# Filler matmuls on the TensorEngine across the whole kernel to hold its clock up, with the banks for the experts' scatter made the same for both direct pairs

A Trainium2 kernel in raw Bass, reviewed for correctness before it was run.

## The reference

~~~python
import jax, jax.numpy as jnp
from jax import lax
import numpy as np
D_MODEL = 1024
BATCH = 1
SEQ = 128
DEPTH = 2
DEC_BATCH = 1
DEC_SEQ = 256
PAST_LEN = 128
GRID_W = 64
EPS = 1e-6
CONV_CH = 512
CONV_WIDTH = 31
N_Q_HEADS = 8
N_KV_HEADS = 2
Q_PER_KV = N_Q_HEADS // N_KV_HEADS
HEAD_DIM = 128
Q_BLOCK = 128
ROPE_THETA = 10000.0
ATTN_WIDTH = N_Q_HEADS * HEAD_DIM
KV_WIDTH = N_KV_HEADS * HEAD_DIM
IN0_WIDTH = 2 * CONV_CH + ATTN_WIDTH + 2 * KV_WIDTH
OUT0_WIDTH = CONV_CH + ATTN_WIDTH
SPLIT0 = [CONV_CH, 2 * CONV_CH, 2 * CONV_CH + ATTN_WIDTH, 2 * CONV_CH + ATTN_WIDTH + KV_WIDTH]
RET_HEADS = 8
RET_DK = 128
RET_DV = 256
RET_CHUNK = 128
RET_QK_WIDTH = RET_HEADS * RET_DK
RET_V_WIDTH = RET_HEADS * RET_DV
IN1_WIDTH = 2 * RET_QK_WIDTH + 3 * RET_V_WIDTH
SPLIT1 = [RET_QK_WIDTH, 2 * RET_QK_WIDTH, 2 * RET_QK_WIDTH + RET_V_WIDTH, 2 * RET_QK_WIDTH + 2 * RET_V_WIDTH]
N_GROUPS = 4
EXPERTS_PER_GROUP = 4
N_EXPERTS = N_GROUPS * EXPERTS_PER_GROUP
EXPERT_FF = 512
TOP_K = 2
kernel_name = 'hybrid_diffusion_conv_gqa_retention_hmoe_step'
def rmsnorm(x, g):
    xf = x.astype(jnp.float32)
    y = xf * lax.rsqrt(jnp.mean(xf * xf, axis=-1, keepdims=True) + EPS)
    return (y * g.astype(jnp.float32)).astype(x.dtype)
def layernorm(x, g, b):
    xf = x.astype(jnp.float32)
    mu = jnp.mean(xf, axis=-1, keepdims=True)
    var = jnp.mean(jnp.square(xf - mu), axis=-1, keepdims=True)
    y = (xf - mu) * lax.rsqrt(var + EPS)
    return (y * g.astype(jnp.float32) + b.astype(jnp.float32)).astype(x.dtype)
def grid_rope_tables(n_tokens, dim):
    rows = n_tokens // GRID_W
    t = jnp.arange(rows * GRID_W)
    pos = jnp.stack([t // GRID_W, t % GRID_W]).astype(jnp.float32)
    n_freq = dim // 4
    freqs = ROPE_THETA ** (-jnp.arange(n_freq, dtype=jnp.float32) / n_freq)
    ang = pos[:, :, None] * freqs
    return jnp.cos(ang), jnp.sin(ang)
def apply_grid_rope(x, cos, sin):
    dim = x.shape[-1]
    half, quarter = dim // 2, dim // 4
    xf = x.astype(jnp.float32)
    def rot(xa, c, s):
        x1, x2 = xa[..., :quarter], xa[..., quarter:]
        return jnp.concatenate([x1 * c - x2 * s, x1 * s + x2 * c], axis=-1)
    out = jnp.concatenate([rot(xf[..., :half], cos[0], sin[0]), rot(xf[..., half:], cos[1], sin[1])], axis=-1)
    return out.astype(x.dtype)
def block_attention(q, k, v):
    B, H, G, T, hd = q.shape
    nb = T // Q_BLOCK
    kf, vf = k.astype(jnp.float32), v.astype(jnp.float32)
    qb = jnp.moveaxis(q.reshape(B, H, G, nb, Q_BLOCK, hd), 3, 0)
    scale = hd ** -0.5
    def attend(qi):
        s = jnp.einsum('bhgqd,bhkd->bhgqk', qi.astype(jnp.float32), kf) * scale
        p = jax.nn.softmax(s, axis=-1)
        return jnp.einsum('bhgqk,bhkd->bhgqd', p, vf)
    o = lax.map(attend, qb)
    return jnp.moveaxis(o, 0, 3).reshape(B, H, G, T, hd).astype(q.dtype)
def mix_attn_conv(h, rope, ctx_kv, in_w, conv_w, conv_b, conv_norm_g, conv_norm_b, q_norm_g, k_norm_g, out_w):
    B, T, _ = h.shape
    a_val, a_gate, q, k, v = jnp.split(h @ in_w, SPLIT0, axis=-1)
    a = a_val * jax.nn.sigmoid(a_gate)
    a = lax.conv_general_dilated(a, conv_w[:, None, :], (1,), [(CONV_WIDTH // 2, CONV_WIDTH // 2)],
                                 dimension_numbers=('NWC', 'WIO', 'NWC'), feature_group_count=CONV_CH) + conv_b
    a = jax.nn.silu(layernorm(a, conv_norm_g, conv_norm_b))
    q = rmsnorm(q.reshape(B, T, N_Q_HEADS, HEAD_DIM), q_norm_g).transpose(0, 2, 1, 3)
    k = rmsnorm(k.reshape(B, T, N_KV_HEADS, HEAD_DIM), k_norm_g).transpose(0, 2, 1, 3)
    v = v.reshape(B, T, N_KV_HEADS, HEAD_DIM).transpose(0, 2, 1, 3)
    if rope is not None:
        q = apply_grid_rope(q, *rope)
        k = apply_grid_rope(k, *rope)
    keys, vals = k, v
    if ctx_kv is not None:
        keys = jnp.concatenate([ctx_kv[0].astype(k.dtype), k], axis=2)
        vals = jnp.concatenate([ctx_kv[1].astype(v.dtype), v], axis=2)
    o = block_attention(q.reshape(B, N_KV_HEADS, Q_PER_KV, T, HEAD_DIM), keys, vals)
    o = o.reshape(B, N_Q_HEADS, T, HEAD_DIM).transpose(0, 2, 1, 3).reshape(B, T, ATTN_WIDTH)
    return jnp.concatenate([a, o], axis=-1) @ out_w, (k, v)
def retention_chunkwise(q, k, v, log_gamma, state0):
    B, H, T, dk = q.shape
    dv = v.shape[-1]
    C = RET_CHUNK
    n = T // C
    f32 = jnp.float32
    qc = jnp.moveaxis(q.astype(f32).reshape(B, H, n, C, dk), 2, 0)
    kc = jnp.moveaxis(k.astype(f32).reshape(B, H, n, C, dk), 2, 0)
    vc = jnp.moveaxis(v.astype(f32).reshape(B, H, n, C, dv), 2, 0)
    pos = jnp.arange(C, dtype=f32)
    diff = pos[:, None] - pos[None, :]
    lg = log_gamma.astype(f32)[:, None, None]
    intra = jnp.where(diff >= 0, jnp.exp(lg * jnp.maximum(diff, 0.0)), 0.0)
    q_dec = jnp.exp(lg[:, :, 0] * (pos + 1.0))[:, :, None]
    k_dec = jnp.exp(lg[:, :, 0] * (C - 1.0 - pos))[:, :, None]
    chunk_dec = jnp.exp(lg * C)
    def step(S, blk):
        qi, ki, vi = blk
        s = jnp.einsum('bhqd,bhkd->bhqk', qi, ki) * intra
        y = jnp.einsum('bhqk,bhke->bhqe', s, vi) + jnp.einsum('bhqd,bhde->bhqe', qi, S) * q_dec
        S = S * chunk_dec + jnp.einsum('bhkd,bhke->bhde', ki * k_dec, vi)
        return S, y
    S, y = lax.scan(step, state0.astype(f32), (qc, kc, vc))
    return jnp.moveaxis(y, 0, 2).reshape(B, H, T, dv), S
def head_rms(y):
    y = y * lax.rsqrt(jnp.mean(y * y, axis=-1, keepdims=True) + EPS)
    B, H, T, dv = y.shape
    return y.transpose(0, 2, 1, 3).reshape(B, T, H * dv)
def mix_retention(h, rope, states, in_w, decay_fwd, decay_bwd, out_w):
    B, T, _ = h.shape
    q, k, v, g_f, g_b = jnp.split(h @ in_w, SPLIT1, axis=-1)
    q = q.reshape(B, T, RET_HEADS, RET_DK).transpose(0, 2, 1, 3)
    k = k.reshape(B, T, RET_HEADS, RET_DK).transpose(0, 2, 1, 3)
    v = v.reshape(B, T, RET_HEADS, RET_DV).transpose(0, 2, 1, 3)
    if rope is not None:
        q = apply_grid_rope(q, *rope)
        k = apply_grid_rope(k, *rope)
    k = k * (RET_DK ** -0.5)
    log_gamma_f = -jnp.exp(decay_fwd.astype(jnp.float32))
    log_gamma_b = -jnp.exp(decay_bwd.astype(jnp.float32))
    if states is None:
        s0_f = jnp.zeros((B, RET_HEADS, RET_DK, RET_DV), jnp.float32)
        s0_b = s0_f
    else:
        s0_f, s0_b = states
    y_f, s_f = retention_chunkwise(q, k, v, log_gamma_f, s0_f)
    y_b, s_b = retention_chunkwise(jnp.flip(q, 2), jnp.flip(k, 2), jnp.flip(v, 2), log_gamma_b, s0_b)
    y_b = jnp.flip(y_b, 2)
    mixed = (jax.nn.silu(g_f.astype(jnp.float32)) * head_rms(y_f)
             + jax.nn.silu(g_b.astype(jnp.float32)) * head_rms(y_b))
    return mixed.astype(h.dtype) @ out_w, (s_f, s_b)
def hier_moe(h, grp_w, grp_b, rtr_w, rtr_b, w_gate, w_up, w_down):
    B, T, D = h.shape
    x = h.reshape(B * T, D)
    g_logits = (x @ grp_w + grp_b).astype(jnp.float32)
    g_prob = jax.nn.softmax(g_logits, axis=-1)
    g_idx = jnp.argmax(g_logits, axis=-1)
    g_w = jnp.take_along_axis(g_prob, g_idx[:, None], axis=-1)
    e_all = (jnp.einsum('nd,gde->nge', x, rtr_w) + rtr_b).astype(jnp.float32)
    e_logits = jnp.take_along_axis(e_all, g_idx[:, None, None], axis=1)[:, 0]
    top_v, top_i = lax.top_k(e_logits, TOP_K)
    top_w = jax.nn.softmax(top_v, axis=-1) * g_w
    expert_id = g_idx[:, None] * EXPERTS_PER_GROUP + top_i
    combine = jnp.sum(jax.nn.one_hot(expert_id, N_EXPERTS, dtype=jnp.float32) * top_w[..., None], axis=1)
    hidden = jax.nn.silu(jnp.einsum('nd,edf->nef', x, w_gate)) * jnp.einsum('nd,edf->nef', x, w_up)
    y = jnp.einsum('nef,efd->nd', hidden * combine[:, :, None].astype(hidden.dtype), w_down)
    return y.reshape(B, T, D)
def trunk_layer(x, cond, mod_w, mod_b, norm_mix_g, norm_ffn_g, moe_params, mixer_fn):
    mod = (jax.nn.silu(cond) @ mod_w + mod_b).reshape(cond.shape[0], 6, D_MODEL)
    shift_m, scale_m, gate_m, shift_f, scale_f, gate_f = [mod[:, i, None, :] for i in range(6)]
    h = rmsnorm(x, norm_mix_g) * (1.0 + scale_m) + shift_m
    out, ctx_tensors = mixer_fn(h)
    x = x + gate_m * out
    h = rmsnorm(x, norm_ffn_g) * (1.0 + scale_f) + shift_f
    x = x + gate_f * hier_moe(h, *moe_params)
    return x, ctx_tensors
def setup_inputs(seed: int = 0) -> dict:
    key = jax.random.key(seed)
    ks = iter(jax.random.split(key, 80))
    def nrm(shape, scale):
        return scale * jax.random.normal(next(ks), shape, jnp.float32)
    D = D_MODEL
    inp = {}
    inp['x_prompt'] = nrm((BATCH, SEQ, D), 1.0)
    inp['x_sample'] = nrm((DEC_BATCH, DEC_SEQ, D), 1.0)
    inp['cache_k0'] = nrm((DEC_BATCH, N_KV_HEADS, PAST_LEN, HEAD_DIM), 1.0)
    inp['cache_v0'] = nrm((DEC_BATCH, N_KV_HEADS, PAST_LEN, HEAD_DIM), 1.0)
    inp['state_ret_fwd1'] = nrm((DEC_BATCH, RET_HEADS, RET_DK, RET_DV), 0.1)
    inp['state_ret_bwd1'] = nrm((DEC_BATCH, RET_HEADS, RET_DK, RET_DV), 0.1)
    inp['c'] = nrm((DEC_BATCH, D), 1.0)
    inp['c_ctx'] = nrm((D,), 1.0)
    def moe(i):
        inp['moe_grp_w%d' % i] = nrm((D, N_GROUPS), D ** -0.5)
        inp['moe_grp_b%d' % i] = nrm((N_GROUPS,), 0.01)
        inp['moe_rtr_w%d' % i] = nrm((N_GROUPS, D, EXPERTS_PER_GROUP), D ** -0.5)
        inp['moe_rtr_b%d' % i] = nrm((N_GROUPS, EXPERTS_PER_GROUP), 0.01)
        inp['moe_w_gate%d' % i] = nrm((N_EXPERTS, D, EXPERT_FF), D ** -0.5)
        inp['moe_w_up%d' % i] = nrm((N_EXPERTS, D, EXPERT_FF), D ** -0.5)
        inp['moe_w_down%d' % i] = nrm((N_EXPERTS, EXPERT_FF, D), EXPERT_FF ** -0.5)
    inp['norm_mix_g0'] = 1.0 + nrm((D,), 0.05)
    inp['mod_w0'] = nrm((D, 6 * D), 0.5 * D ** -0.5)
    inp['mod_b0'] = nrm((6 * D,), 0.02)
    inp['in_w0'] = nrm((D, IN0_WIDTH), D ** -0.5)
    inp['conv_w0'] = nrm((CONV_WIDTH, CONV_CH), CONV_WIDTH ** -0.5)
    inp['conv_b0'] = nrm((CONV_CH,), 0.02)
    inp['conv_norm_g0'] = 1.0 + nrm((CONV_CH,), 0.05)
    inp['conv_norm_b0'] = nrm((CONV_CH,), 0.02)
    inp['q_norm_g0'] = 1.0 + nrm((HEAD_DIM,), 0.05)
    inp['k_norm_g0'] = 1.0 + nrm((HEAD_DIM,), 0.05)
    inp['out_w0'] = nrm((OUT0_WIDTH, D), OUT0_WIDTH ** -0.5)
    inp['norm_ffn_g0'] = 1.0 + nrm((D,), 0.05)
    moe(0)
    inp['norm_mix_g1'] = 1.0 + nrm((D,), 0.05)
    inp['mod_w1'] = nrm((D, 6 * D), 0.5 * D ** -0.5)
    inp['mod_b1'] = nrm((6 * D,), 0.02)
    inp['in_w1'] = nrm((D, IN1_WIDTH), D ** -0.5)
    base = jnp.log(-jnp.log1p(-(2.0 ** (-5.0 - jnp.arange(RET_HEADS, dtype=jnp.float32)))))
    inp['ret_decay_fwd1'] = base + nrm((RET_HEADS,), 0.05)
    inp['ret_decay_bwd1'] = base + nrm((RET_HEADS,), 0.05)
    inp['out_w1'] = nrm((RET_V_WIDTH, D), RET_V_WIDTH ** -0.5)
    inp['norm_ffn_g1'] = 1.0 + nrm((D,), 0.05)
    moe(1)
    inp['final_norm_g'] = 1.0 + nrm((D,), 0.05)
    return inp
def reference(x_prompt, x_sample, cache_k0, cache_v0, state_ret_fwd1, state_ret_bwd1, c, c_ctx,
              norm_mix_g0, mod_w0, mod_b0, in_w0, conv_w0, conv_b0, conv_norm_g0, conv_norm_b0,
              q_norm_g0, k_norm_g0, out_w0, norm_ffn_g0,
              moe_grp_w0, moe_grp_b0, moe_rtr_w0, moe_rtr_b0, moe_w_gate0, moe_w_up0, moe_w_down0,
              norm_mix_g1, mod_w1, mod_b1, in_w1, ret_decay_fwd1, ret_decay_bwd1, out_w1, norm_ffn_g1,
              moe_grp_w1, moe_grp_b1, moe_rtr_w1, moe_rtr_b1, moe_w_gate1, moe_w_up1, moe_w_down1,
              final_norm_g):
    n_lat = x_sample.shape[1]
    rope_attn = grid_rope_tables(n_lat, HEAD_DIM)
    rope_ret = grid_rope_tables(n_lat, RET_DK)
    layers = [
        dict(mod=(mod_w0, mod_b0), norms=(norm_mix_g0, norm_ffn_g0), mixer_fn=mix_attn_conv, rope=rope_attn,
             mixer=(in_w0, conv_w0, conv_b0, conv_norm_g0, conv_norm_b0, q_norm_g0, k_norm_g0, out_w0),
             moe=(moe_grp_w0, moe_grp_b0, moe_rtr_w0, moe_rtr_b0, moe_w_gate0, moe_w_up0, moe_w_down0),
             cache=(cache_k0, cache_v0)),
        dict(mod=(mod_w1, mod_b1), norms=(norm_mix_g1, norm_ffn_g1), mixer_fn=mix_retention, rope=rope_ret,
             mixer=(in_w1, ret_decay_fwd1, ret_decay_bwd1, out_w1),
             moe=(moe_grp_w1, moe_grp_b1, moe_rtr_w1, moe_rtr_b1, moe_w_gate1, moe_w_up1, moe_w_down1),
             cache=(state_ret_fwd1, state_ret_bwd1)),
    ]
    xp, xs = x_prompt, x_sample
    new_state = []
    for layer in range(DEPTH):
        p = layers[layer]
        mixer_fn, rope, mparams, cache = p['mixer_fn'], p['rope'], p['mixer'], p['cache']
        xp, ctx_tensors = trunk_layer(xp, c_ctx[None, :], p['mod'][0], p['mod'][1], p['norms'][0], p['norms'][1],
                                      p['moe'], lambda h: mixer_fn(h, None, None, *mparams))
        new_state.extend(ctx_tensors)
        xs, _ = trunk_layer(xs, c, p['mod'][0], p['mod'][1], p['norms'][0], p['norms'][1],
                            p['moe'], lambda h: mixer_fn(h, rope, cache, *mparams))
    y_prompt = rmsnorm(xp, final_norm_g)
    y_sample = rmsnorm(xs, final_norm_g)
    new_k0, new_v0, new_state_ret_fwd1, new_state_ret_bwd1 = new_state
    return (y_prompt, y_sample, new_k0, new_v0, new_state_ret_fwd1, new_state_ret_bwd1)
_drawn_inputs = setup_inputs
def setup_inputs(seed=0):
    import zlib
    import numpy as np
    out = dict(_drawn_inputs(seed))
    spreads = {}
    factors = {'cache_k0': 4.251,
     'cache_v0': 3.805,
     'conv_b0': 4.79,
     'conv_norm_g0': 4.287,
     'conv_norm_b0': 8.0,
     'q_norm_g0': 8.0,
     'norm_ffn_g0': 3.02,
     'moe_grp_b0': 8.0,
     'moe_rtr_b0': 8.0,
     'norm_ffn_g1': 3.443,
     'moe_grp_b1': 8.0,
     'moe_rtr_b1': 8.0}
    for name, (base, spread) in spreads.items():
        noise = np.random.default_rng([zlib.crc32(name.encode()), seed]).standard_normal(out[name].shape)
        drawn = base * np.exp(spread * noise) if base else spread * noise
        out[name] = __import__('jax').numpy.asarray(drawn.astype(out[name].dtype))
    for name, factor in factors.items():
        out[name] = (out[name] * factor).astype(out[name].dtype)
    return out
~~~

## The kernel before

This version passed the check below.

Parts that the change does not touch are left out, as marked.

~~~python
from contextlib import ExitStack
import numpy as np
import concourse.bass as bass
from concourse import mybir
F32 = mybir.dt.float32
I32 = mybir.dt.int32
U32 = mybir.dt.uint32
ALU = mybir.AluOpType
ACT = mybir.ActivationFunctionType
AX = mybir.AxisListType.X
P = 128
D = 1024
KD = D // P
TT = 3
NT = TT * P
SLOT = 4096
NRING = 6
NSLOT = 8
LOW = 9064
CONV = 512
CB = CONV // P
TAPS = 31
PAD = TAPS // 2
MODW, MODS = 2048, 4
CTX0 = PAD
LAT0 = PAD + P + PAD + PAD
APAD = LAT0 + 2 * P + PAD
CVN = APAD - 2 * PAD
TOKCOL = [CTX0 - PAD, LAT0 - PAD, LAT0 - PAD + P]
QH, KH, HD = 8, 2, 128
HQK = QH + KH
QPK = QH // KH
RH, DK, DV = 8, 128, 256
NG, EG, NE = 4, 4, 16
PAIRS = NE // 2
FF = 512
CAP = 64
OVC = CAP // 2
OVS = (NT - CAP) // OVC
MORE = 10
DIRECT = PAIRS - 2
BY_ROWS = (4, 5)
UROWS = 2 * OVC
YROWS = (DIRECT + MORE) * P
EPS = 1e-6
BIG = 1e30
C_ID, C_SEL8, C_EPS, C_SEL4 = 0, 128, 136, 138
C_EARLY = 142
C_ONE, C_IOTA, C_UPPER = 142, 270, 334
C_DF, C_DB, C_MF, C_MB = 462, 590, 718, 846
C_COS, C_SIN = 974, 1230
C_POS, C_SEL20 = 1486, 1490
C_TOK, C_E64, C_STEP, C_LAND, C_TRI = 1510, 1513, 1529, 1539, 1559
C_DESC, C_EARLIER = 1623, 1627
C_ALL = 1643
V_MODB, V_NG, V_COND = 0, 96, 128
V_EARLY = 144
V_CB, V_CNG, V_CNB, V_CW = 144, 148, 152, 156
V_RW, V_RB, V_DEC, V_QKG = 280, 600, 640, 656
V_ALL = 912
STEP_CHUNK = {"q": 0, "k": 2, "v": 4, "f": 8, "b": 12}
# ... lines 62 to 80 left out
RET = plan_retention()
MODS_BEHIND = [[(0, 4)], [(0, 5)], [(0, 6), (0, 7)], [(0, 8)], [(0, 9), (0, 10)], [(0, 11)], [(1, 0), (1, 1)], [(1, 2)], [(1, 3)]]
MODS_BEHIND = [[("mod", l, c) for l, c in m] for m in MODS_BEHIND]
MODS_ATTENTION = [("mod", 1, c) for c in range(MODS, 3 * MODS)]
PRE_TAPS, QK_TAPS = 7, 4
# ... lines 86 to 96 left out
TAP_ORDER = plan_taps()
STREAM, PLACE = [], []
MOE_SLOTS = ((2, 3, 6, 7, 4, 0, 5, 1), (4, 6, 2, 0, 5, 7, 3, 1))
APART = NSLOT
LANDING = 6 * DIRECT - 2
TERMS, SUMS = 1, 2
HALF = 256
# ... lines 104 to 138 left out
INDEX = {key: i for i, key in enumerate(STREAM)}
USES = [sum(PLACE[j] == PLACE[i] for j in range(i)) for i in range(len(STREAM))]
BEFORE = [max([j for j in range(i) if PLACE[j] == PLACE[i]], default=None) for i in range(len(STREAM))]
JOBS = {}
for _c, _k in ((0, CB), (1, CB), (2, TT), (3, TT), (4, TT)):
    for _t in range(_k):
        JOBS[(0, _c, _t)] = len(JOBS) + 1
for _kind, _s, _t in RET:
    if _kind == "job":
        JOBS[(1, _s, _t)] = len(JOBS) + 1
JOBS0 = 2 * CB + 3 * TT
MOD_COLS = (5, 0)
FIRST_MOD, FIRST_COLS = 6, 0
def mod_bank(g):
    return 6 + g % 2 if g < 4 else 1 + g % 2
FIRST_BANKS = ((1, 2, 3), (7, 4, 5))
GLU_BANK = ((6, 1, 2, 3), (0, 4, 5, 7))
SECOND_BANKS = ((5, 6), (3, 4), (7, 5))
BACK = ((0, 0), (1, 0), (0, 1), (2, 0), (1, 1), (2, 1))
BACK_BANK = ((2, 3, 4, 7, 5, 6), (2, 3, 4, 7, 0, 1))
FEW_BACK = ((1, 2), (2, 6), (0, 4))
STEPS = ((5, 4, 1), (9, 4, 5))
NORM_BANKS = {1: (6, 0, 2), 3: (6, 4, 2)}
BACK_TO_H = {1: (4, 6, 0), 3: (0, 4, 6)}
def turn_bank(s, t, half):
    if s in NORM_BANKS:
        return NORM_BANKS[s][t] + half
    if s == 0:
        return FIRST_BANKS[half][t]
    return SECOND_BANKS[t][half]
def sel_count(l, p):
    return sum(BY_ROWS[:l]) + p + 1
def rows_count(l, p):
    return sum(PAIRS - n for n in BY_ROWS[:l]) + p - BY_ROWS[l] + 1
def rows_buffer(l, p):
# ... lines 174 to 180 left out
PLAIN = ("q0",)
STEPS1 = [st for kind, st, t in RET if kind == "job" and t == 0 and st not in PLAIN]
PAIR_NO = {st: n for n, st in enumerate(STEPS1)}
# ... lines 184 to 188 left out
JOB_EVENTS = [e for e in RET if e[0] == "job"]
OUT_EVENTS = [e for e in RET if e[0] == "out"]
SHARED = [use for e in RET for use in bank_uses(e)]
ROPES = [e for e in JOB_EVENTS if e[1][0] in "qk" and e[2] > 0]
UNTIL = {e: n for n, e in enumerate(SHARED)}
COPIED = [e for e in JOB_EVENTS if e[2] == 0 or e[1] in PLAIN or (e[1][0] in "fb" and e[2] == 2)]
COPY_NO = {e: n + 1 for n, e in enumerate(COPIED)}
OUT_NO = {e: n + 1 for n, e in enumerate(OUT_EVENTS)}
ROPE_NO = {e: n + 1 for n, e in enumerate(ROPES)}
ROPED = {e: sum(r in RET[:RET.index(e)] for r in ROPES) for e in OUT_EVENTS}
LAST_JOB = JOBS[(1,) + JOB_EVENTS[-1][1:]]
def backbone_kernel(nc, x_in, cst, par, fgain, cache_k, cache_v, st_in, mod_w, in_w, out_w, w_gate,
                    w_up, w_down, y_out, new_k, new_v, st_out):
    with ExitStack() as ctx:
        def sb(name, shape, dt=F32):
            return ctx.enter_context(nc.sbuf_tensor(name, shape, dt))[:]
        def sem(name):
            return ctx.enter_context(nc.semaphore(name))
        PS = ctx.enter_context(nc.psum_tensor("PS", [P, 8, 512], F32))
        ring = sb("ring", [P, NRING * SLOT])
        x = sb("x", [P, TT, D])
        hT = sb("hT", [P, KD, NT])
        gate_row = sb("gate_row", [P, 2, D])
        C = sb("C", [P, C_ALL])
        V = sb("V", [P, V_ALL])
# ... lines 214 to 221 left out
        AREA = LOW + 2 * SLOT
        area = sb("area", [P, AREA])
        ident, ones = C[:, C_ID:C_ID + P], C[:, C_ONE:C_ONE + P]
        eps = C[:, C_EPS:C_EPS + 1]
        iota_cap = C[:, C_IOTA:C_IOTA + CAP]
# ... lines 227 to 231 left out
        def cutter(*areas):
            left = [[a, 0, n] for a, n in areas]
            def take(*shape):
                n = int(np.prod(shape))
                a = next(a for a in left if a[1] + n <= a[2])
                v = a[0][:, a[1]:a[1] + n]
                a[1] += n
                if len(shape) == 1:
                    return v
                names = "abcd"[:len(shape)]
                return v.rearrange(f"p ({' '.join(names)}) -> p {' '.join(names)}", **dict(zip(names, shape)))
            return take
        hd = [nc.dram_tensor(f"hd{l}", [NT, D], F32).ap() for l in range(2)]
        yd = nc.dram_tensor("yd", [YROWS + OVS * UROWS, D], F32).ap()
# ... lines 246 to 257 left out
        diag_f = G.rearrange("p a b -> p (a b)").rearrange("p (c k j) -> p c k j", c=2, k=KD)
        hc = cutter((hT.rearrange("p a b -> p (a b)"), KD * NT))
        gT, gT_ov, y_ov = hc(KD, P), hc(KD, P), hc(D)
        over = y_ov[:, 0:TT * NE * OVS].rearrange("p (a b) -> p a b", b=OVS)
        more = y_ov[:, 512:512 + PAIRS * OVS].rearrange("p (a b) -> p a b", b=OVS)
        tri = y_ov[:, 640:640 + PAIRS * PAIRS].rearrange("p (a b) -> p a b", b=PAIRS)
        gT_few = gT_ov.rearrange("p a b -> p (a b)")[:, NT:NT + KD * UROWS].rearrange("p (a b) -> p a b", a=KD)
        selT = gT_ov.rearrange("p a b -> p (a b)")[:, 0:NT].rearrange("p (a b) -> p a b", a=TT)
        ygate = [ysb, y_ov]
        back = [slot(MOE_SLOTS[l][LANDING % NSLOT]).rearrange("p (a b) -> p a b", a=4) for l in range(2)]
# ... lines 268 to 384 left out
        def _(sp):
# ... lines 386 to 392 left out
            def kept(l, k):
# ... lines 394 to 409 left out
                elif l == 1 and k > 4:
                    sp.wait_ge(rB_mm, TT * RH)
                    sp.wait_ge(yr_sq, RH)
            sp.dma_start(V[:, 0:V_EARLY], par[:, 0:V_EARLY]).then_inc(par_loaded, 16)
            sp.dma_start(C[:, 0:C_EARLY], cst[:, 0:C_EARLY]).then_inc(par_loaded, 16)
            for t in range(TT):
                sp.dma_start(x[:, t, :], x_in[t * P:(t + 1) * P, :]).then_inc(x_loaded[t], 16)
            for i, (kind, l, c) in enumerate(STREAM):
                if i == 2:
# ... lines 419 to 439 left out
                            sp.dma_start(dst.rearrange("p a b -> p (a b)"), expert(l, c)[:, half * 2 * D:(half + 1) * 2 * D]
                                         ).then_inc(ring_loaded[APART], 16)
                        continue
                    if c <= NSLOT:
                        kept(l, PLACE[i])
                    free(i)
                    fill(i, expert(l, c))
            sp.wait_ge(expert_free[2], 4 * PAIRS - 2)
            sp.dma_start(fg, fgain).then_inc(fg_loaded, 16)
            for t in range(TT):
                sp.wait_ge(y_ready, t + 1)
                sp.dma_start(y_out[t * P:(t + 1) * P, :], h[:, t, :]).then_inc(y_stored, 16)
            sp.wait_ge(y_stored, 16 * TT)
        @block.tensor
        def _(pe):
            def first_modulation(h, part):
                i = INDEX[("mod", 0, 2 * h + part)]
                arrived(pe, i)
                if h and part == 0:
                    pe.wait_ge(mod_copied, 1)
                w = slot(PLACE[i]).rearrange("p (k b n) -> p k b n", k=4, b=2)
                for kk in range(4):
                    for b in range(2):
                        j = 2 * b + kk % 2
                        mm = pe.matmul(PS[32 * j:32 * j + 32, FIRST_MOD, :], cond[:, 4 * part + kk, :], w[:, kk, b, :],
                                       start=part == 0 and kk < 2, stop=part == 1 and kk >= 2)
                mm.then_inc(mod_mm, 1)
            def first_columns(h):
                pe.wait_ge(mod_copied, h + 1)
                for i in range(4):
                    o = 16 * h + 4 * i
                    mm = pe.matmul(PS[:, FIRST_COLS, o:o + 4], modrow[:, 1 - h, i * P:(i + 1) * P],
                                   C[:, C_SEL4:C_SEL4 + 4], start=True, stop=True)
                mm.then_inc(mod_col_mm, 1)
            def columns(l, g):
                pe.wait_ge(mod_copied, g + 2)
                for i in range(4):
                    o = ((g % 3) * 4 + i) * 8
                    mm = pe.matmul(PS[:, MOD_COLS[l], o:o + 8], modrow[:, g % 2, i * P:(i + 1) * P],
                                   C[:, C_SEL8:C_SEL8 + 8], start=True, stop=True)
                mm.then_inc(mod_col_mm, 1)
            def modulation(l, chunks):
# ... lines 482 to 486 left out
                        need(pe, mod_copied, g if g > 1 else 0)
                    for kk in range(2):
                        for j in range(4):
                            mm = pe.matmul(PS[32 * j:32 * j + 32, mod_bank(g), :], cond[:, 2 * part + kk, :],
                                           wslot(i)[:, kk, j * 512:j * 512 + 512], start=part == 0 and kk == 0,
                                           stop=part == MODS - 1 and kk == 1)
                    mm.then_inc(mod_mm, 1)
                    if part == 0 and c and (l, c) != (0, MODS):
                        columns(l, g - 1)
                if (l, chunks[-1]) == (1, 11):
                    columns(l, g)
            def norm_turn(s):
                for t in range(TT):
                    turn_tile(s, t)
                if s:
                    pe.wait_ge(hT_dve, TT * s + 2)
                    pe.wait_ge(hT_act, TT * s + 2)
                    back_to_h(s, 0)
                    pe.wait_ge(hT_dve, TT * s + 4)
                    pe.wait_ge(hT_act, TT * s + 4)
            def turn_tile(s, t):
                pe.wait_ge(xn_ready, TT * s + t + 1)
                for half in range(2):
                    if t == 2 and s == 2:
                        pe.wait_ge(hT_dve, TT * s + 2)
                    for i in range(4):
                        k = 4 * half + i
                        mm = pe.transpose(PS[:, turn_bank(s, t, half), i * P:(i + 1) * P], xn[:, t, k * P:(k + 1) * P], ident)
                    mm.then_inc(xnT_mm, 1)
            def back_to_h(s, t):
                for half in range(2):
                    for i in range(4):
                        mm = pe.transpose(PS[:, BACK_TO_H[s][t] + half, i * P:(i + 1) * P], hT[:, 4 * half + i, cols(t)], ident)
                    mm.then_inc(hback_mm, 1)
            def gate_rows(s, banks, chunks=range(2)):
                for c in chunks:
                    pe.wait_ge(diag_ready, 2 * s + c + 1)
                    for half in range(2):
                        pe.matmul(PS[:, banks[2 * c + half], :], ones,
                                  diags[s][:, c, 4 * half:4 * half + 4, :].rearrange("p a b -> p (a b)"),
                                  start=True, stop=True).then_inc(gate_mm, 1)
            def project(lhs, rhs, out, ks=range(KD)):
                for k in ks:
                    mm = pe.matmul(out, lhs(k), rhs(k), start=k == 0, stop=k == KD - 1)
                return mm
            def glu_part(c, b, ks=range(KD)):
                i = INDEX[("in", 0, c)]
                return project(lambda k: wslot(i)[:, k, b * P:(b + 1) * P], lambda k: hT[:, k, :], PS[:, GLU_BANK[c][b], 0:NT], ks)
            pe.wait_ge(cond_ready, 2)
            first_modulation(0, 0)
            norm_turn(0)
            first_modulation(0, 1)
            first_columns(0)
            pe.wait_ge(in_half, 16)
            pe.wait_ge(hT_dve, 2)
            pe.wait_ge(hT_act, 2)
            for b in (1, 2):
                glu_part(0, b, range(4))
            first_modulation(1, 0)
            first_modulation(1, 1)
            glu_part(0, 3, range(2))
            first_columns(1)
            glu_part(0, 3, range(2, 4))
            glu_part(0, 0, range(4))
            arrived(pe, INDEX[("in", 0, 0)])
            pe.wait_ge(hT_dve, 4)
            pe.wait_ge(hT_act, 4)
            for b in range(CB):
                glu_part(0, b, range(4, KD)).then_inc(proj_mm, 1)
# ... lines 556 to 558 left out
            for n in range(3 * TT):
# ... lines 560 to 563 left out
                else:
                    pe.wait_ge(qk_copied, n - 2)
                project(lambda k: hT[:, k, cols(n % TT)], lambda k: wslot(i)[:, k, :], PS[:, n % 3, :]).then_inc(proj_mm, 1)
                if n == 0:
                    pe.wait_ge(sig_done, CB)
# ... lines 569 to 578 left out
            for n in range(3 * TT):
# ... lines 580 to 585 left out
                for i, hd in enumerate(heads):
                    mm = pe.transpose(PS[:, n % 3, i * P:(i + 1) * P], qk[:, t, hd, :], ident)
                if c == 2 and t == 0:
                    for i in range(KH):
                        mm = pe.transpose(PS[:, n % 3, (KH + i) * P:(KH + i + 1) * P], kc[:, i, :], ident)
                mm.then_inc(qkT_mm, 1)
            pe.wait_ge(glu_done, CB)
            pe.wait_ge(gate_copied, 4)
            pe.wait_ge(qkT_copied, 3 * TT)
            for u in range(TT * QH + 3):
                if u < TT * QH:
# ... lines 597 to 600 left out
                    pe.matmul(PS[:, 3 + u % 2, 0:n], qT[:, hd, cols(t)], keys.rearrange("p a b -> p (a b)"),
                              start=True, stop=True).then_inc(s_mm, 1)
                    if u % 3 == 0:
                        modulation(1, [MODS + u // 3])
                if 2 <= u < TT * QH + 2:
# ... lines 606 to 608 left out
                    for i in range(1 if w < QH else 3):
                        mm = pe.transpose(PS[:, 5 + w % 2, i * P:(i + 1) * P], pr[:, w % 3, i * P:(i + 1) * P], ident)
                    mm.then_inc(prT_mm, 1)
                if u >= 3:
# ... lines 613 to 628 left out
            def conv_tokens(t):
                if t == 2:
                    pe.wait_ge(z_ready, 1)
                for b in range(CB):
                    mm = pe.transpose(PS[:, 6 + t % 2, b * P:(b + 1) * P], cv[:, b, TOKCOL[t]:TOKCOL[t] + P], ident)
                mm.then_inc(ln_mm, 1)
            def conv_back(t):
# ... lines 636 to 638 left out
                for b in range(CB):
                    mm = pe.transpose(PS[:, (7, 6, 7)[t], b * P:(b + 1) * P], z[:, t, b * P:(b + 1) * P], ident)
                mm.then_inc(zT_mm, 1)
            def out0(n):
# ... lines 643 to 665 left out
            def experts(l):
                s = 2 * l + 1
                norm_turn(s)
                for kk in range(2):
                    for j in range(4):
                        o = V_RW + 160 * l + 20 * (4 * kk + j)
                        mm = pe.matmul(PS[32 * j:32 * j + 32, 3, 0:NT], V[:, o:o + 32], hT[:, 4 * kk + j, :],
                                       start=kk == 0, stop=kk == 1)
                mm.then_inc(router_part, 1)
                pe.wait_ge(router_copied, l + 1)
                for t in range(TT):
                    mm = pe.matmul(PS[:, 2, 20 * t:20 * t + 20], parts[:, t, :], C[:, C_SEL20:C_SEL20 + 20],
                                   start=True, stop=True)
                mm.then_inc(router_mm, 1)
                back_to_h(s, 1)
                back_to_h(s, 2)
                pe.wait_ge(mem_ready, l + 1)
                for v in range(TT + 1):
                    mm = pe.matmul(PS[:, 3, 0:64], ones if v else C[:, C_UPPER:C_UPPER + P],
                                   mem7[:, TT - v:TT - v + 4, :].rearrange("p a b -> p (a b)"), start=v == 0, stop=v == TT)
                mm.then_inc(rank_mm, 1)
                pe.wait_ge(h_copied, 6 * l + 6)
                base = PAIRS * l
                def here(c):
                    i = INDEX[("moe", l, c)]
                    arrived(pe, i)
                    if PLACE[i] == APART:
                        return [[v.rearrange("p a b -> p (a b)")[:, 512 * k:512 * k + 512] for k in range(4)] for v in (gate_row, G)]
                    w, n = wslot(i), 2 if c % 6 >= 4 else 4
                    return [[w[:, n * e + k, :] for k in range(n)] for e in range(2)]
                def token_rows(p):
                    pe.wait_ge(early_ready, rows_count(l, p))
# ... lines 698 to 701 left out
                def turn_tokens(p, half):
                    pe.wait_ge(g_loaded[rows_buffer(l, p)], rows_landed(l, p))
                    for i in range(4):
                        k = 4 * half + i
                        mm = pe.transpose(PS[:, 2 + half, i * P:(i + 1) * P], G[:, rows_buffer(l, p), k * P:(k + 1) * P], ident)
                    mm.then_inc(gath_mm, 1)
                def next_tokens(p, half):
# ... lines 709 to 714 left out
                def up(j, p, half_mm):
                    W = [[], []]
                    for half in range(2):
# ... lines 718 to 726 left out
                        W = [W[e] + w[e] for e in range(2)]
                    return mm, W
                def hid_turn():
                    for i in range(4):
                        mm = pe.transpose(PS[:, 4, i * P:(i + 1) * P], hid[:, i * P:(i + 1) * P], ident)
                    return mm
                def down(p):
                    W = [[], []]
                    for part in range(2):
# ... lines 736 to 746 left out
                        W = [W[e] + w[e] for e in range(2)]
                    return W
                def gather(half, pick):
                    for i in range(4):
                        k = 4 * half + i
                        for t in range(TT):
                            mm = pe.matmul(PS[:, 2 + half, i * P:(i + 1) * P], h[:, t, k * P:(k + 1) * P],
                                           pick[:, t, :], start=t == 0, stop=t == TT - 1)
                    return mm
                def turn_picks(pick):
                    for t in range(TT):
                        mm = pe.transpose(PS[:, 7, t * P:(t + 1) * P], pick[:, t, :], ident)
                    return mm
                def scatter(p, n):
                    t, half = BACK[n]
                    return pe.matmul(PS[:, BACK_BANK[p - DIRECT][n], :], selT[:, t, :],
                                     ygate[cnd(t)][:, half * 512:half * 512 + 512], start=True, stop=True)
                def up_few(j, W):
                    for k in range(KD):
                        for half in range(2):
                            for e in range(2):
                                o = 64 * half + OVC * e
                                mm = pe.matmul(PS[o:o + OVC, j, 0:HALF], gT_few[:, k, OVC * e:OVC * e + OVC],
                                               W[e][k][:, half * HALF:half * HALF + HALF], start=k == 0, stop=k == KD - 1)
                    return mm
                def down_few(W):
                    for k in range(4):
                        for half in range(2):
                            for e in range(2):
                                o = 64 * half + OVC * e
                                mm = pe.matmul(PS[o:o + OVC, 5, :], hidT[:, k % 2, 64 * (k // 2) + OVC * e:64 * (k // 2) + OVC * e + OVC],
                                               W[e][k][:, half * 512:half * 512 + 512], start=k == 0, stop=k == 3)
                    return mm
                def unit(p, a, b, c, e, W):
# ... lines 781 to 795 left out
                    for i in range(2):
                        mm = pe.transpose(PS[:, 4, i * P:(i + 1) * P], hid[:, i * P:(i + 1) * P], ident)
                    mm.then_inc(ov_pe, 1)
                    pe.wait_ge(ov_act, b + 3)
                    down_few(W[4:6]).then_inc(ov_pe, 1)
                    if p >= DIRECT:
                        for t, bank in FEW_BACK:
                            pe.wait_ge(ov_dve, c + (3 if t else 4))
                            for half in range(2):
                                q = slice(64 * half, 64 * half + UROWS)
                                mm = pe.matmul(PS[:, bank + half, :], selT[q, t, :], ygate[cnd(t)][q, 0:512],
                                               start=True, stop=True)
                            if t:
                                mm.then_inc(ov_pe, 1)
                        mm.then_inc(ov_pe, 1)
                def pair(p):
# ... lines 812 to 816 left out
                        pe.wait_ge(gate_copied, 4 * s + 4)
                    mm, W = up(0, p, gate_half)
                    mm.then_inc(egate_mm, 1)
                    mm, w = up(1, p, up_half)
                    mm.then_inc(eup_mm, 1)
                    W += w
                    next_tokens(p, 0)
                    if direct:
                        need(pe, x_added, 6 * d)
                        need(pe, ov_dve, c)
                        pe.wait_ge(selw_ready, d + 1)
                        turn_picks(sel).then_inc(selT_mm, 1)
                    if p == 0:
                        pe.wait_ge(counts_ready, l + 1)
                    n = pe.value_load(counts[0:1, p:p + 1], min_val=0, max_val=NT)
                    pe.wait_ge(hid_ready, g + 1)
                    hid_turn().then_inc(hidT_mm, 1)
                    next_tokens(p, 1)
                    if BY_ROWS[l] <= p + 3 < PAIRS:
                        token_rows(p + 3)
                    if p == 1:
                        gate_rows(s, (0, 1, 2, 3), [0])
                        pe.wait_ge(gath_copied, 2 * g + 4)
                        gate_rows(s, (0, 1, 2, 3), [1])
                    pe.wait_ge(hidT_copied, g + 1)
                    need(pe, y_copied, 2 * (DIRECT * l + min(p, DIRECT)))
                    need(pe, ov_act, b)
                    W += down(p)
                    if direct:
                        pe.wait_ge(selT_copied, d + 1)
                        if p == DIRECT:
# ... lines 848 to 865 left out
                                    with pe.If(n > v * OVC + u * OVC + CAP):
                                        unit(p, v * da + u * da + a, v * db + u * db + b, v * dc + u * dc + c, v + u + e, W)
                                    with pe.Else():
                                        pe.wait_ge(ov_pe, v * da + u * da + a)
                                        pe.sem_inc(ov_pe, da)
                                    pe.nop()
                            pe.nop()
                    pe.nop()
                pe.wait_ge(sel_ready, sel_count(l, 0))
                gather(0, sel).then_inc(gath_mm, 1)
                pe.wait_ge(counts_ready, l + 1)
                gather(1, sel).then_inc(gath_mm, 1)
                for p in range(PAIRS):
                    pair(p)
            experts(0)
            turn_tile(2, 0)
            turn_tile(2, 1)
            def out1(j, part, ks):
                i, t, half = INDEX[("out", 1, j)], part // 2, part % 2
                for k in ks:
                    mm = pe.matmul(PS[:, UNTIL[("out", j, part)] % 3, :], mixT[:, k, cols(t)],
                                   wslot(i)[:, k, half * 512:half * 512 + 512], start=k == 0, stop=k == 3)
                return mm
            def bank_free(n):
                if n >= 3:
                    kind, st, t = SHARED[n - 3]
                    if kind == "job":
                        pe.wait_ge(job_copied, COPY_NO[SHARED[n - 3]])
                    elif kind == "out":
                        pe.wait_ge(out_add, OUT_NO[SHARED[n - 3]])
                    elif t == 0:
# ... lines 897 to 903 left out
            for ev in RET:
# ... lines 905 to 908 left out
                if kind == "job" and ev not in UNTIL:
                    w, m = wslot(INDEX[("in", 1, a)]), PAIR_NO[a]
                    first, second, third = (UNTIL[("prod", a, i)] for i in range(3))
                    if b == 1:
                        bank_free(first)
                        product(first, 0, lambda k: hT[:, k, cols(1)], lambda k: w[:, k, 0:HALF])
                        product(first, 1, lambda k: hT[:, 4 + k, cols(1)], lambda k: w[:, 4 + k, 0:HALF]).then_inc(prod_mm, 1)
                        bank_free(second)
                        if m == 0:
# ... lines 918 to 922 left out
                    else:
                        pe.wait_ge(term_ready, 4 * m + 4)
                        product(second, 1, lambda k: hT[:, 4 + k, cols(2)], lambda k: term[:, 3, k, :]).then_inc(prod_mm, 1)
                        bank_free(third)
                        for j in range(2):
                            mm = product(third, j, lambda k: hsum[:, j, k, :], lambda k: term[:, j, k, :])
                        mm.then_inc(proj_mm, 1)
                elif kind == "job":
                    i = INDEX[("in", 1, a)]
                    arrived(pe, i)
                    if a == "q0":
# ... lines 934 to 938 left out
                        pe.wait_ge(hT_act, 2 * TT + 2 + b)
                    project(lambda k: hT[:, k, cols(b)], lambda k: wslot(i)[:, k, :], PS[:, n % 3, :]).then_inc(proj_mm, 1)
                elif kind == "out":
                    arrived(pe, INDEX[("out", 1, a)])
# ... lines 943 to 951 left out
                elif kind == "turn":
# ... lines 953 to 956 left out
                    for t in range(TT):
                        for j, src in enumerate((qtok, ktok)):
                            need(pe, turn_copied, 6 * a + 2 * t + j - 1 if t else 0)
                            for i in range(4):
                                mm = pe.transpose(PS[:, 3 + j, i * P:(i + 1) * P], src[:, t, i * P:(i + 1) * P], ident)
                            mm.then_inc(turn_mm, 1)
                elif kind == "A":
# ... lines 964 to 967 left out
                    for t in range(TT):
                        mm = pe.matmul(PS[:, 3, cols(t)], k1T[:, a % 4, cols(t)], q1T[:, a % 4, cols(t)],
                                       start=True, stop=True)
                    mm.then_inc(rA_mm, 1)
                    pe.wait_ge(kd_ready, a + 1)
                    pe.wait_ge(job_copied, COPY_NO[("job", f"v{a // 2}", 0)])
                    pe.wait_ge(sums_done, 6 * PAIR_NO[f"v{a // 2}"] + 6)
                    for i, t in enumerate((0, 0, 1, 2)):
                        mm = pe.matmul(PS[:, 4 + i // 2, (i % 2) * DV:(i % 2 + 1) * DV], kd[:, i, :], v[:, t, o:o + DV],
                                       start=True, stop=True)
                        if i % 2:
                            mm.then_inc(rA_mm, 1)
                elif kind == "B":
# ... lines 981 to 986 left out
                    for t in range(TT):
                        own, state = ((6, None), (7, 3), (4, 5))[t]
                        for d in range(2):
                            mm = pe.matmul(PS[:, own, d * DV:(d + 1) * DV], smask[:, d, t, :], v[:, t, o:o + DV],
                                           start=True, stop=True)
                        if t:
                            for d in range(2):
                                s0 = st0[:, a % 2, d, :] if t == 1 + d else st1[:, d, :]
                                mm = pe.matmul(PS[:, state, d * DV:(d + 1) * DV], q1T[:, a % 4, cols(t)], s0,
                                               start=True, stop=True)
                        mm.then_inc(rB_mm, 1)
                elif kind == "C":
# ... lines 999 to 1009 left out
        def _(act):
# ... lines 1011 to 1022 left out
            def norm_stats(s, t):
                if s and t == 0:
                    preload(ACT.Sqrt)
                if s == 0:
                    act.wait_ge(x_loaded[t], 16)
                else:
                    act.wait_ge(x_ready, TT * (s - 1) + t + 1)
# ... lines 1030 to 1078 left out
            act.sem_inc(ov_stored, 16)
            act.wait_ge(par_loaded, 32)
            act.wait_ge(cond_ready, 1)
            act.activation(cond[:, :, 0:2], V[:, V_COND:V_COND + 16].rearrange("p (k c) -> p k c", c=2),
# ... lines 1083 to 1091 left out
            for b in range(CB):
                act.wait_ge(proj_mm, JOBS[(0, 1, b)])
                act.activation(sig[:, b, :], PS[:, GLU_BANK[1][b], 0:NT], ACT.Sigmoid).then_inc(sig_done, 1)
            for n in range(3 * TT):
                c, t = n // TT, n % TT
# ... lines 1097 to 1167 left out
            def experts(l):
# ... lines 1169 to 1180 left out
                base = PAIRS * l
                def copy2(dst, bank):
                    for half in range(2):
                        a = act.activation(dst[:, half * 512:half * 512 + 512], PS[:, bank + half, :], ACT.Copy)
# ... lines 1185 to 1219 left out
                def pair(p):
# ... lines 1221 to 1243 left out
                    if direct:
                        act.wait_ge(selT_mm, d + 1)
                        act.activation(selT.rearrange("p a b -> p (a b)"), PS[:, 7, 0:NT], ACT.Copy).then_inc(selT_copied, 1)
                    act.wait_ge(hidT_mm, g + 1)
                    act.activation(hidT.rearrange("p a b -> p (a b)"), PS[:, 4, :], ACT.Copy).then_inc(hidT_copied, 1)
# ... lines 1249 to 1475 left out
        def _(dve):
# ... lines 1477 to 1558 left out
            def rope(a, b, src, heads, cos, sin):
# ... lines 1560 to 1568 left out
                return dve.tensor_tensor(src, a, b, ALU.add)
            dve.wait_ge(par_loaded, 32)
            first_norm()
            dve.wait_ge(pad_zero, 1)
# ... lines 1573 to 1677 left out
            def experts(l):
# ... lines 1679 to 1786 left out
                def back_to_x(t):
                    dve.wait_ge(y1_scaled, TT * l + t + 1)
                    dve.wait_ge(y2_back[t], 16 * (l + 1))
                    link(dve.scalar_tensor_tensor(y1[l][t], y2[l][t], there[:, 1, t:t + 1], y1[l][t], ALU.mult, ALU.add))
                    link(dve.tensor_tensor(y1[l][t], y1[l][t], gate_row[:, cnd(t), :], ALU.mult))
                    dve.tensor_tensor(x[:, t, :], x[:, t, :], y1[l][t], ALU.add).then_inc(combined, 1)
                    dve.wait_ge(combined, TT * l + t + 1)
                def gated():
                    for half in range(2):
                        for c in range(2):
                            yield half, c, dve.tensor_tensor(ygate[c][:, half * 512:half * 512 + 512], PS[:, 5 + half, :],
                                                             gate_row[:, c, half * 512:half * 512 + 512], ALU.mult)
                def add(p, n):
                    t, half = BACK[n]
                    c = slice(half * 512, half * 512 + 512)
                    return dve.tensor_tensor(x[:, t, c], x[:, t, c], PS[:, BACK_BANK[p - DIRECT][n], :], ALU.add)
                def pair(p):
                    g, direct, last = base + p, p >= DIRECT, p == PAIRS - 1
                    a, b, c, _, e = unit_counts(l, p)
                    d = 2 * l + p - DIRECT
                    da, db, dc = STEPS[direct]
                    n = dve.value_load(counts[0:1, p:p + 1], min_val=0, max_val=NT)
                    if BY_ROWS[l] <= p + 3 < PAIRS:
                        picks(p + 3, sel_ov).then_inc(early_ready, 1)
                    if p + 1 <= DIRECT:
                        dve.wait_ge(gath_mm, 2 * g + 2)
                        if p + 1 < BY_ROWS[l]:
                            picks(p + 1, sel).then_inc(sel_ready, 1)
                        elif p + 1 == DIRECT:
                            link(picks(p + 1, sel))
                            weighted(p + 1, sel).then_inc(selw_ready, 1)
# ... lines 1818 to 1843 left out
                    def unit(a, b, c):
# ... lines 1845 to 1850 left out
                        if direct:
                            dve.wait_ge(ov_pe, a + 6)
                            for k in (1, 0):
# ... lines 1854 to 1857 left out
                                i.then_inc(ov_dve, 1)
                            for n3, (t, bank) in enumerate(FEW_BACK):
                                dve.wait_ge(ov_pe, a + 7 + n3)
                                i = dve.tensor_tensor(x[:, t, :], x[:, t, :],
                                                      PS[:, bank:bank + 2, :].rearrange("p a b -> p (a b)"), ALU.add)
                            i.then_inc(ov_dve, 1)
                            dve.wait_ge(ov_dve, c + 5)
# ... lines 1865 to 2105 left out
def kernel(**inputs):
# ... lines 2107 to 2126 left out
    def given(name, v):
        arrays[name] = _np.ascontiguousarray(v)
        return nc.dram_tensor(name, v.shape, _mybir.dt.from_np(v.dtype), kind="ExternalInput").ap()
    def made(name, shape):
        return nc.dram_tensor(name, shape, _mybir.dt.from_np(_np.dtype("float32")), kind="ExternalOutput").ap()
# ... lines 2132 to 2160 left out
~~~

## The change

The TensorEngine idles at several points while it waits for weights, norms, routing or the gated product, and after an idle window its clock drops. A helper `keep_busy(bank, n, rhs)` issues short identity matmuls whose results nobody reads, into a PSUM bank that the next real work overwrites. It is placed at the start, around the first modulation columns, in the norms, before the rank matmuls, in the last expert pair and between the layers. `BACK_BANK` becomes one tuple for both direct pairs, so that bank 0 is free for the filler that follows the first layer's experts.

~~~diff
--- before.py
+++ after.py
@@ -154,9 +154,9 @@
 FIRST_BANKS = ((1, 2, 3), (7, 4, 5))
 GLU_BANK = ((6, 1, 2, 3), (0, 4, 5, 7))
 SECOND_BANKS = ((5, 6), (3, 4), (7, 5))
 BACK = ((0, 0), (1, 0), (0, 1), (2, 0), (1, 1), (2, 1))
-BACK_BANK = ((2, 3, 4, 7, 5, 6), (2, 3, 4, 7, 0, 1))
+BACK_BANK = (2, 3, 4, 7, 5, 6)
 FEW_BACK = ((1, 2), (2, 6), (0, 4))
 STEPS = ((5, 4, 1), (9, 4, 5))
 NORM_BANKS = {1: (6, 0, 2), 3: (6, 4, 2)}
 BACK_TO_H = {1: (4, 6, 0), 3: (0, 4, 6)}
@@ -451,8 +451,11 @@
                 sp.dma_start(y_out[t * P:(t + 1) * P, :], h[:, t, :]).then_inc(y_stored, 16)
             sp.wait_ge(y_stored, 16 * TT)
         @block.tensor
         def _(pe):
+            def keep_busy(bank, n, rhs):
+                for _ in range(n):
+                    pe.matmul(PS[:, bank, 0:rhs.shape[-1]], ident, rhs, start=True, stop=True)
             def first_modulation(h, part):
                 i = INDEX[("mod", 0, 2 * h + part)]
                 arrived(pe, i)
                 if h and part == 0:
@@ -498,8 +501,9 @@
             def norm_turn(s):
                 for t in range(TT):
                     turn_tile(s, t)
                 if s:
+                    keep_busy({1: 5, 3: 1}[s], 2, C[:, 0:512])
                     pe.wait_ge(hT_dve, TT * s + 2)
                     pe.wait_ge(hT_act, TT * s + 2)
                     back_to_h(s, 0)
                     pe.wait_ge(hT_dve, TT * s + 4)
@@ -531,13 +535,18 @@
                 return mm
             def glu_part(c, b, ks=range(KD)):
                 i = INDEX[("in", 0, c)]
                 return project(lambda k: wslot(i)[:, k, b * P:(b + 1) * P], lambda k: hT[:, k, :], PS[:, GLU_BANK[c][b], 0:NT], ks)
+            pe.wait_ge(par_loaded, 32)
+            pe.wait_ge(x_loaded[0], 16)
+            keep_busy(FIRST_COLS, 6, x[:, 0, 0:512])
             pe.wait_ge(cond_ready, 2)
             first_modulation(0, 0)
             norm_turn(0)
             first_modulation(0, 1)
+            keep_busy(FIRST_COLS, 1, x[:, 0, 0:256])
             first_columns(0)
+            keep_busy(GLU_BANK[0][2], 2, x[:, 0, 0:384])
             pe.wait_ge(in_half, 16)
             pe.wait_ge(hT_dve, 2)
             pe.wait_ge(hT_act, 2)
             for b in (1, 2):
@@ -678,8 +687,9 @@
                                    start=True, stop=True)
                 mm.then_inc(router_mm, 1)
                 back_to_h(s, 1)
                 back_to_h(s, 2)
+                keep_busy(3, 2, hT[:, 0, :])
                 pe.wait_ge(mem_ready, l + 1)
                 for v in range(TT + 1):
                     mm = pe.matmul(PS[:, 3, 0:64], ones if v else C[:, C_UPPER:C_UPPER + P],
                                    mem7[:, TT - v:TT - v + 4, :].rearrange("p a b -> p (a b)"), start=v == 0, stop=v == TT)
@@ -758,9 +768,9 @@
                         mm = pe.transpose(PS[:, 7, t * P:(t + 1) * P], pick[:, t, :], ident)
                     return mm
                 def scatter(p, n):
                     t, half = BACK[n]
-                    return pe.matmul(PS[:, BACK_BANK[p - DIRECT][n], :], selT[:, t, :],
+                    return pe.matmul(PS[:, BACK_BANK[n], :], selT[:, t, :],
                                      ygate[cnd(t)][:, half * 512:half * 512 + 512], start=True, stop=True)
                 def up_few(j, W):
                     for k in range(KD):
                         for half in range(2):
@@ -828,8 +838,10 @@
                         turn_picks(sel).then_inc(selT_mm, 1)
                     if p == 0:
                         pe.wait_ge(counts_ready, l + 1)
                     n = pe.value_load(counts[0:1, p:p + 1], min_val=0, max_val=NT)
+                    if p == PAIRS - 1:
+                        keep_busy(3, 2, C[:, 0:512])
                     pe.wait_ge(hid_ready, g + 1)
                     hid_turn().then_inc(hidT_mm, 1)
                     next_tokens(p, 1)
                     if BY_ROWS[l] <= p + 3 < PAIRS:
@@ -877,8 +889,9 @@
                 gather(1, sel).then_inc(gath_mm, 1)
                 for p in range(PAIRS):
                     pair(p)
             experts(0)
+            keep_busy(0, 4, C[:, 0:512])
             turn_tile(2, 0)
             turn_tile(2, 1)
             def out1(j, part, ks):
                 i, t, half = INDEX[("out", 1, j)], part // 2, part % 2
@@ -1798,9 +1811,9 @@
                                                              gate_row[:, c, half * 512:half * 512 + 512], ALU.mult)
                 def add(p, n):
                     t, half = BACK[n]
                     c = slice(half * 512, half * 512 + 512)
-                    return dve.tensor_tensor(x[:, t, c], x[:, t, c], PS[:, BACK_BANK[p - DIRECT][n], :], ALU.add)
+                    return dve.tensor_tensor(x[:, t, c], x[:, t, c], PS[:, BACK_BANK[n], :], ALU.add)
                 def pair(p):
                     g, direct, last = base + p, p >= DIRECT, p == PAIRS - 1
                     a, b, c, _, e = unit_counts(l, p)
                     d = 2 * l + p - DIRECT
~~~

## The check

The check is the build for the chip, then a run in the instruction-level simulator with its race detector on. The run must end, and the outputs must be finite and agree with the reference within bounds. The ways it can end:

A. it passes
B. a data race: two accesses to the same memory (SBUF, PSUM or DRAM) that nothing orders, a PSUM bank conflict among them
C. a semaphore race: a wait that different increments can meet, or an increment or clear that is not ordered with a wait and can change what the wait sees
D. deadlock or hang: instructions wait on each other for ever, whether the build finds the cycle, the simulator stops, or the run times out
E. NaN or inf turns up in an output or on the way
F. wrong values: finite, but they differ from the reference by more than the check allows
G. a read of memory that was never written or still holds another tile's data, or an access out of bounds
H. the build refuses the kernel: no space, an operand or instruction that the hardware rules do not allow, or a check of the builder such as low-precision accumulation
I. the chip stops the program with an error

## The review, before the run

The arithmetic is unchanged and no filler carries a `then_inc`, so semaphore counts stay as they were. The risk is PSUM ownership. Every filler is a `start=True` matmul that overwrites its bank, so all readers of that bank must be ordered before it. As the Trainium skill's PSUM page states, two engines on one bank and quadrant at once is already a fault, even at different columns.

**Start, bank 0.** `pe.wait_ge(par_loaded, 32)` covers both early loads, so `ident` is there. `x_loaded[0]` covers the operand. Nothing has used bank 0 yet. Safe.

**Before `first_columns(0)`, bank 0.** The column matmuls follow in PE order, and nobody reads the bank until `mod_col_mm`. Bank 6 holds the only accumulation that runs across parts, and it is not touched. Safe.

**After `first_columns(0)`.** The call is `keep_busy(GLU_BANK[0][2], 2, x[:, 0, 0:384])`.
- `GLU_BANK[0]` is `(6, 1, 2, 3)`, so the filler writes bank 2, columns 0 to 383.
- `turn_bank(0, t, half)` is `FIRST_BANKS[half][t]` with `((1, 2, 3), (7, 4, 5))`. `norm_turn(0)` has therefore just put tile 1's first half, k = 0..3, into bank 2.
- The readers are the VectorE instructions that form `hT`. They apply shift and scale, which differ by feature and by condition. Those values come from bank 0, written by `first_columns(0)`, so these reads can only start after it.
- The PE's proof that the reads are over is `pe.wait_ge(hT_dve, 2)` and `pe.wait_ge(hT_act, 2)`. Both stand after the filler.
- The only wait between the transposes and the filler that could help is `mod_copied >= 1`. That covers the copy of bank 6 into `modrow`, not bank 2.

Before the change, the first new write to bank 2 was `glu_part(0, 2, range(4))`, behind those waits. Now the write is unordered against the `hT` reads, and in time it very likely comes first. Tile 1's k = 0..2 would then be rows of `x`, which would also give wrong values. Of the first GLU banks only bank 6 is free here, because `mod_copied` has released it; 1, 2 and 3 all hold transposes.

**`norm_turn`, bank 5 (s=1) and bank 1 (s=3).** The tile transposes use 6,7,0,1,2,3 and 6,7,4,5,2,3, so neither filler hits them. `xn_ready` for all three tiles implies that the earlier sums into `x` are done. The next user is `back_to_h(s, 0)`. `C[:, 0:512]` includes late columns, but the PE has already read `ones` from that part. The late load is not shown; one DMA is assumed.

**Before the ranks, bank 3.** `router_copied` has been waited for, and the rank matmuls come next in PE order. Reading `hT[:, 0, :]` precedes any write of `gT`, which needs the later `gath_mm`. Safe.

**Pair 7, bank 3.** `need(pe, x_added, 6 * d)` and `need(pe, ov_dve, c)` cover pair 6's scatter and its overflow units. Pair 7's own scatter comes later. Safe.

**`BACK_BANK` for pair 7, now banks 5 and 6.** Scatter 4 needs the fourth `gated()` product, by which time both banks have been read. `turn_tile(2, 0)` also writes 5 and 6. It waits for `xn_ready`, which needs tile 0 of `x` final, and the overflow units add to that tile after the scatter. This is probably ordered, but the `x_ready` lines are not shown. It ranks second in doubt.

**After `experts(0)`, bank 0.** Its last readers are covered by `hid_ready` or `ov_act`, and the scatter no longer uses it. Safe.

Shapes are within 512 fp32 columns, operands are finite, and no new wait can block. The least trust belongs to the filler on `GLU_BANK[0][2]`. The race detector should report PE's write of bank 2 against the `hT` reads before any output is compared.

A 10%, B 80%, C 1%, D 1%, E 1%, F 4%, G 1%, H 1%, I 1%

Forecast: B

## The result

The version failed with a data race.

~~~text
PsumBankConflict: PSUM bank conflict (core 0): DVE READ(PS) and the earlier PE WRITE(PS) both use PSUM bank 2, partitions 0-31, and nothing orders them: the earlier instruction is PE instruction #53 and engine DVE is only synchronized with PE instructions through #51. Two engines may not access one 2048-byte PSUM bank within the same 32-partition quadrant at the same time, reads included and whether or not their bytes overlap (here partitions 0-127 on PE and 0-127 on DVE): the bank is one single-ported RAM per partition and the hardware does not arbitrate. On trn2 the NEFF runs to completion and NRT reports TRAINIUM_NC_ERROR_TYPE_PSUM_COLLISION (NRT_EXEC_COMPLETED_WITH_ERR, code 1004), a colliding read can return corrupted data and a colliding Activation or DVE write is mostly dropped; measured for every pairing of a PE write, an Activation read or write and a DVE read or write in one block, clean across quadrants and across banks. Order the two with a semaphore wait, or put them on different banks. (neuron-cc's scheduler fences such pairs, in a pass concourse does not run; Tile serializes the accesses to each PSUM bank.)
Prior Instruction I-441 :  PE Matmult out=[dt.float32@PS_set+1024:[[4096, 128], [1, 384]]] in=[dt.float32@x_set:[[3072, 128], [1, 384]], dt.float32@C_set:[[1643, 128], [1, 128]]] start_tensor_calc=True stop_tensor_calc=True tile_size=(128, 128) tile_position=(0, 0) 
Current Instruction I-11087 : DVE TensorScalarPtr wait:S[xnT_mm]>=6 out=[dt.float32@hT_set+128:[[3072, 128], [1, 256]]] in=[dt.float32@PS_set+1024:[[4096, 128], [512, 2], [1, 128]], dt.float32@gain_set+1:[[64, 128], [1, 1]], dt.float32@modc_set+1:[[192, 128], [1, 1]]] op0=AluOpType.mult reverse0=False op1=AluOpType.add reverse1=False apply_transpose=False is_tensor_scalar_addr=False is_scalar_tensor_tensor=False is_tensor_tensor_scan=False negate_second_output=False 
~~~

## The repair

A later version passed the same check. Against the failing version:

~~~diff
--- before.py
+++ after.py
@@ -539,19 +539,19 @@
             pe.wait_ge(par_loaded, 32)
             pe.wait_ge(x_loaded[0], 16)
             keep_busy(FIRST_COLS, 6, x[:, 0, 0:512])
             pe.wait_ge(cond_ready, 2)
             first_modulation(0, 0)
             norm_turn(0)
             first_modulation(0, 1)
             keep_busy(FIRST_COLS, 1, x[:, 0, 0:256])
             first_columns(0)
-            keep_busy(GLU_BANK[0][2], 2, x[:, 0, 0:384])
+            keep_busy(FIRST_MOD, 2, x[:, 0, 0:384])
             pe.wait_ge(in_half, 16)
             pe.wait_ge(hT_dve, 2)
             pe.wait_ge(hT_act, 2)
             for b in (1, 2):
                 glu_part(0, b, range(4))
             first_modulation(1, 0)
             first_modulation(1, 1)
             glu_part(0, 3, range(2))
             first_columns(1)
~~~

## Why

**The line at fault.** The cause is `keep_busy(GLU_BANK[0][2], 2, x[:, 0, 0:384])`. `GLU_BANK[0]` is `(6, 1, 2, 3)`, so the two filler matmuls write columns 0 to 383 of bank 2. The tool's prior instruction matches: its output starts at element 1024 (1024 / 512 = 2), runs for 384 columns, and its inputs are `x` and `ident`.

**What bank 2 held.** `turn_bank(0, t, half)` is `FIRST_BANKS[half][t]` with `((1, 2, 3), (7, 4, 5))`. So `norm_turn(0)` put the first half of tile 1 in bank 2 and that of tile 2 in bank 3. The tool's DVE instruction reads 128 columns of banks 2 and 3 and writes `hT` from element 128 for 256 columns. That is feature block 0 of tiles 1 and 2. It also takes a scalar from `modc_set`.

**The order of events, counted on PE.**
- The first `keep_busy` issues 6 matmuls, `first_modulation(0, 0)` 8, and `norm_turn(0)` 3 × 2 × 4 = 24 transposes.
- `first_modulation(0, 1)` issues 8, the next filler 1, and `first_columns(0)` 4. The total is 51.
- The bank 2 fillers are therefore #52 and #53.

The tool says that DVE is synchronized with PE only through #51 and that the conflict is with #53. By this count #51 is the last matmul of `first_columns(0)`, the one with `mod_col_mm`, and #53 is the second filler. DVE's own `xnT_mm` >= 6 proves only that the transposes are done.

The fillers have no `then_inc`, so no increment of theirs orders them with DVE. PE has no wait between `first_columns(0)` and the fillers. Its proof that bank 2 has been read, `pe.wait_ge(hT_dve, 2)` and `pe.wait_ge(hT_act, 2)`, stands after them. Before the change the next write to bank 2 was `glu_part(0, 2, range(4))`, behind those waits.

In the simulator the filler came first, so blocks 0 to 2 of tile 1 had already been replaced by `x[:, 0, 0:384]`. A comparison of values would probably have failed too; that was not run.

**The repair.** The one changed line is `keep_busy(FIRST_MOD, 2, x[:, 0, 0:384])`, which is bank 6.
- Bank 6's sum is finished by `first_modulation(0, 1)`. `first_columns(0)` has already waited for `mod_copied` to reach 1 before it reads `modrow`, so the bank has been read out.
- The next PE writer of bank 6 is `first_modulation(1, 0)`, whose `start=True` matmuls replace the filler. `glu_part(0, 0, range(4))` comes later still.

This cures the fault. The filler no longer destroys pending data, and no order had to be faked for the checker.

**What has nothing to do with it.** The other `keep_busy` calls and the single `BACK_BANK` tuple are unchanged by the repair, and the repaired version passed the check. That closes the doubt about banks 5 and 6 in the last pair as far as this check goes.

**Not settled.** The DVE line that waits for `mod_col_mm` is left out above, so that link rests on the count of 51. The report names only DVE; whether ScalarE also reads bank 2 here is not shown. No run above shows whether the fillers keep the clock up.

## On a chip

Yes, it would do harm. The Trainium skill's PSUM page reports that a TensorE write and a VectorE read overlapping on one bank and quadrant raise `PSUM_COLLISION` and mostly return wrong data to the reader. By the code, fillers that finish before the read, without overlapping it, would still leave rows of `x` where `hT` expects transposed, normalised values.

## The review in hindsight

The review was right, with the right letter, line and bank. The deciding step was to expand `GLU_BANK[0][2]` to bank 2, expand `FIRST_BANKS` to see that tile 1's transposes were there, and then look for a PE wait on the readers. It found that `pe.wait_ge(hT_dve, 2)` and `pe.wait_ge(hT_act, 2)` "stand after the filler".

It also dismissed the one wait that might have seemed to help, since `mod_copied` covers bank 6 and not bank 2. Its inference that the `hT` reads can only start after `first_columns(0)` is borne out by "only synchronized with PE instructions through #51". Its remark that only bank 6 was free is the repair that was made. Its second doubt, `BACK_BANK` for the last pair, it rated "probably ordered", and the repaired version passed with that line in place. There is no real flaw to name.

## What to carry to other kernels

A matmul whose result nobody reads still takes its PSUM bank, at every column, on each 32-partition quadrant it touches: before adding one, list the last reads and writes by other engines of that bank and those quadrants, and find the wait on the writing engine that stands before the new instruction. A bank being the one the next real work will use does not make it free yet, because the wait that frees it may stand just below the inserted line. Where banks are named through several tables, expand each to numbers and compare them at that point in program order. When choosing a bank for filler, check that the writing engine has already waited for every reader of what the bank holds, that no accumulation is still open in it, and that the next real writer begins with `start=True` in every quadrant that will be read, or finds the bank set to 0 by a memset.
